# Smaller overflow capacity for the third and fourth expert positions of the MoE, with the padding, folding and matmul views that go with it

A Trainium2 kernel in Tile, reviewed for correctness before it was run.

## The reference

~~~python
import jax, jax.numpy as jnp
from jax import lax
import numpy as np
D_MODEL = 1024
BATCH = 1
SEQ = 512
DEPTH = 2
N_BRANCH = 4
HEAD_DIM = 64
BRANCH_WIDTH = D_MODEL // N_BRANCH
N_HEADS = BRANCH_WIDTH // HEAD_DIM
NORM_EPS = 1e-6
RW_DECAY_LORA = 64
RW_AAA_LORA = 64
RW_GATE_LORA = 128
RW_DECAY_SCALE = 0.606531
RW_LN_EPS = 64e-5
SB_BLOCK = 128
RET_CHUNK = 128
RET_GN_EPS = 1e-5
ROPE_BASE = 10000.0
CONV_WIDTH = 31
CONV_LN_EPS = 1e-5
D_FF = 2816
N_EXPERTS = 8
TOP_K = 2
D_FF_EXPERT = 1408
MOE_BLOCK = 256
RW_IN = 3 * BRANCH_WIDTH + RW_DECAY_LORA + RW_AAA_LORA + RW_GATE_LORA
SB_IN = 3 * BRANCH_WIDTH
RET_IN = 4 * BRANCH_WIDTH
CONV_IN = 2 * BRANCH_WIDTH
N_IN = RW_IN + SB_IN + RET_IN + CONV_IN
MIX_SPLITS = [RW_IN, RW_IN + SB_IN, RW_IN + SB_IN + RET_IN]
RW_SPLITS = [BRANCH_WIDTH, 2 * BRANCH_WIDTH, 3 * BRANCH_WIDTH,
             3 * BRANCH_WIDTH + RW_DECAY_LORA, 3 * BRANCH_WIDTH + RW_DECAY_LORA + RW_AAA_LORA]
kernel_name = "hybrid_rwkv7_stickbreak_retnet_conformer_moe"
def _rmsnorm(x, gain, eps=NORM_EPS):
    x32 = x.astype(jnp.float32)
    y = x32 * lax.rsqrt(jnp.mean(x32 * x32, axis=-1, keepdims=True) + eps)
    return (y * gain).astype(x.dtype)
def _layernorm(x, gain, bias, eps):
    x32 = x.astype(jnp.float32)
    xc = x32 - jnp.mean(x32, axis=-1, keepdims=True)
    var = jnp.mean(xc * xc, axis=-1, keepdims=True)
    return (xc * lax.rsqrt(var + eps) * gain + bias).astype(x.dtype)
def _token_shift(x):
    return jnp.pad(x, ((0, 0), (1, 0), (0, 0)))[:, :-1]
def _split_heads(t):
    return t.reshape(t.shape[0], t.shape[1], N_HEADS, HEAD_DIM)
def _rwkv7_mixer(p, mu, w0, w2, a0, a2, g2, k_k, k_a, r_k, ln_w, ln_b):
    B, S, _ = p.shape
    p = p + (_token_shift(p) - p) * mu
    r, k, v, pw, pa, pg = jnp.split(p, RW_SPLITS, axis=-1)
    w = jnp.exp(-RW_DECAY_SCALE * jax.nn.sigmoid((w0 + jnp.tanh(pw) @ w2).astype(jnp.float32)))
    a = jax.nn.sigmoid(a0 + pa @ a2)
    g = jax.nn.sigmoid(pg) @ g2
    r, k, v, w, a = (_split_heads(t) for t in (r, k, v, w, a))
    kk32 = (k * k_k.reshape(N_HEADS, HEAD_DIM)).astype(jnp.float32)
    kk = kk32 / jnp.maximum(jnp.sqrt(jnp.sum(kk32 * kk32, axis=-1, keepdims=True)), 1e-12)
    k = k * (1.0 + (a - 1.0) * k_a.reshape(N_HEADS, HEAD_DIM))
    def step(state, inp):
        r_t, w_t, k_t, v_t, kk_t, a_t = inp
        sa = jnp.einsum('bhvk,bhk->bhv', state, -kk_t)
        state = (state * w_t[:, :, None, :] + sa[..., None] * (kk_t * a_t)[:, :, None, :]
                 + v_t[..., None] * k_t[:, :, None, :])
        return state, jnp.einsum('bhvk,bhk->bhv', state, r_t)
    seq_first = lambda t: jnp.moveaxis(t.astype(jnp.float32), 1, 0)
    state0 = jnp.zeros((B, N_HEADS, HEAD_DIM, HEAD_DIM), jnp.float32)
    _, y = lax.scan(step, state0, tuple(seq_first(t) for t in (r, w, k, v, kk, a)))
    y = jnp.moveaxis(y, 0, 1)
    y = _layernorm(y, ln_w.reshape(N_HEADS, HEAD_DIM), ln_b.reshape(N_HEADS, HEAD_DIM), RW_LN_EPS)
    y = y + jnp.sum(r * k * r_k, axis=-1, keepdims=True) * v
    return (y.reshape(B, S, BRANCH_WIDTH) * g).astype(p.dtype)
def _stick_breaking_mixer(p, q_norm, k_norm):
    B, S, _ = p.shape
    nb = S // SB_BLOCK
    blocks = lambda t: _split_heads(t).reshape(B, nb, SB_BLOCK, N_HEADS, HEAD_DIM).transpose(0, 3, 1, 2, 4)
    q, k, v = (blocks(t) for t in jnp.split(p, 3, axis=-1))
    q = _rmsnorm(q, q_norm) * (HEAD_DIM ** -0.5)
    k = _rmsnorm(k, k_norm)
    idx = jnp.arange(SB_BLOCK)
    rev_incl = (idx[:, None] >= idx[None, :]).astype(jnp.float32)
    diag_mask = idx[None, :] < idx[:, None]
    acc = jnp.zeros((B, N_HEADS, nb, SB_BLOCK), jnp.float32)
    o = jnp.zeros((B, N_HEADS, nb, SB_BLOCK, HEAD_DIM), jnp.float32)
    for d in range(nb):
        n = nb - d
        z = jnp.einsum('bhnqd,bhnkd->bhnqk', q[:, :, d:], k[:, :, :n]).astype(jnp.float32)
        ls = jax.nn.log_sigmoid(-z)
        if d == 0:
            ls = jnp.where(diag_mask, ls, 0.0)
        cum = jnp.einsum('bhnqk,kj->bhnqj', ls, rev_incl)
        log_a = z + cum + acc[:, :, d:, :, None]
        if d == 0:
            log_a = jnp.where(diag_mask, log_a, -jnp.inf)
        attn = jnp.exp(log_a)
        o = o.at[:, :, d:].add(jnp.einsum('bhnqk,bhnkd->bhnqd', attn.astype(v.dtype), v[:, :, :n]).astype(jnp.float32))
        acc = acc.at[:, :, d:].add(cum[..., 0])
    return o.transpose(0, 2, 3, 1, 4).reshape(B, S, BRANCH_WIDTH).astype(p.dtype)
def _rotary(t):
    S = t.shape[1]
    inv_freq = ROPE_BASE ** (-jnp.arange(0, HEAD_DIM, 2, dtype=jnp.float32) / HEAD_DIM)
    ang = jnp.arange(S, dtype=jnp.float32)[:, None] * inv_freq[None, :]
    cos = jnp.cos(ang)[None, :, None, :].astype(t.dtype)
    sin = jnp.sin(ang)[None, :, None, :].astype(t.dtype)
    t1, t2 = jnp.split(t, 2, axis=-1)
    return jnp.concatenate([t1 * cos - t2 * sin, t1 * sin + t2 * cos], axis=-1)
def _retention_mixer(p, gn_w):
    B, S, _ = p.shape
    dt = p.dtype
    q, k, v, gt = jnp.split(p, 4, axis=-1)
    q = _rotary(_split_heads(q))
    k = _rotary(_split_heads(k)) * (HEAD_DIM ** -0.5)
    v = _split_heads(v)
    nc = S // RET_CHUNK
    chunk = lambda t: t.reshape(B, nc, RET_CHUNK, N_HEADS, HEAD_DIM).transpose(0, 3, 1, 2, 4)
    qc, kc, vc = chunk(q), chunk(k), chunk(v)
    log_gamma = jnp.log(1.0 - 2.0 ** (-5.0 - jnp.arange(N_HEADS, dtype=jnp.float32)))
    idx = jnp.arange(RET_CHUNK, dtype=jnp.float32)
    rel = idx[:, None] - idx[None, :]
    intra_decay = jnp.where(rel >= 0, jnp.exp(jnp.maximum(rel, 0.0) * log_gamma[:, None, None]), 0.0)
    k_decay = jnp.exp((RET_CHUNK - 1 - idx)[None, :] * log_gamma[:, None])
    q_decay = jnp.exp((idx + 1.0)[None, :] * log_gamma[:, None])
    chunk_decay = jnp.exp(RET_CHUNK * log_gamma)
    scores = jnp.einsum('bhcqd,bhckd->bhcqk', qc, kc) * intra_decay[None, :, None].astype(dt)
    intra = jnp.einsum('bhcqk,bhckd->bhcqd', scores, vc)
    kv = jnp.einsum('bhckd,bhcke->cbhde', kc * k_decay[None, :, None, :, None].astype(dt), vc)
    def step(state, kv_c):
        return chunk_decay[None, :, None, None] * state + kv_c, state
    _, state_prev = lax.scan(step, jnp.zeros(kv.shape[1:], jnp.float32), kv.astype(jnp.float32))
    inter = jnp.einsum('bhcqd,cbhde->bhcqe', qc * q_decay[None, :, None, :, None].astype(dt),
                       state_prev.astype(dt))
    o = (intra + inter).transpose(0, 2, 3, 1, 4).reshape(B, S, N_HEADS, HEAD_DIM)
    o = _layernorm(o, gn_w.reshape(N_HEADS, HEAD_DIM), 0.0, RET_GN_EPS)
    return o.reshape(B, S, BRANCH_WIDTH) * jax.nn.silu(gt)
def _conformer_conv_mixer(p, dw, db, ln_w, ln_b):
    u_a, u_b = jnp.split(p, 2, axis=-1)
    u = u_a * jax.nn.sigmoid(u_b)
    u = lax.conv_general_dilated(u, dw[:, None, :].astype(u.dtype), window_strides=(1,),
                                 padding=[(CONV_WIDTH - 1, 0)],
                                 dimension_numbers=('NWC', 'WIO', 'NWC'),
                                 feature_group_count=BRANCH_WIDTH) + db
    return jax.nn.silu(_layernorm(u, ln_w, ln_b, CONV_LN_EPS))
def _swiglu(h, w1, w3, w2):
    return (jax.nn.silu(h @ w1) * (h @ w3)) @ w2
def _moe_ffn(h, router, w1, w3, w2):
    B, S, D = h.shape
    T = B * S
    xt = h.reshape(T, D)
    logits = (xt @ router).astype(jnp.float32)
    top_logit, top_idx = lax.top_k(logits, TOP_K)
    gates = jax.nn.softmax(top_logit, axis=-1)
    n_assign = T * TOP_K
    expert = top_idx.reshape(-1)
    token = jnp.arange(n_assign) // TOP_K
    order = jnp.argsort(expert)
    expert_s, token_s, weight_s = expert[order], token[order], gates.reshape(-1)[order]
    x_s = xt[token_s]
    counts = jnp.bincount(expert, length=N_EXPERTS)
    n_blk = n_assign // MOE_BLOCK
    seg_start = jnp.sort(jnp.concatenate([jnp.arange(n_blk) * MOE_BLOCK, jnp.cumsum(counts)[:-1]]))
    seg_end = jnp.concatenate([seg_start[1:], jnp.array([n_assign], seg_start.dtype)])
    seg_blk = jnp.minimum(seg_start // MOE_BLOCK, n_blk - 1)
    seg_exp = expert_s[jnp.minimum(seg_start, n_assign - 1)]
    def segment(args):
        start, end, blk, e = args
        rows = blk * MOE_BLOCK + jnp.arange(MOE_BLOCK)
        xb = lax.dynamic_slice_in_dim(x_s, blk * MOE_BLOCK, MOE_BLOCK, axis=0)
        yb = _swiglu(xb, w1[e], w3[e], w2[e])
        return jnp.where(((rows >= start) & (rows < end))[:, None], yb, 0.0)
    y_seg = lax.map(segment, (seg_start, seg_end, seg_blk, seg_exp))
    y_s = jax.ops.segment_sum(y_seg, seg_blk, num_segments=n_blk).reshape(n_assign, D)
    out = jax.ops.segment_sum(y_s * weight_s[:, None].astype(y_s.dtype), token_s, num_segments=T)
    return out.reshape(B, S, D)
def setup_inputs(seed: int = 0) -> dict:
    key = jax.random.key(seed)
    ks = iter(jax.random.split(key, 40))
    nrm = lambda shape, scale: scale * jax.random.normal(next(ks), shape, jnp.float32)
    L, C = DEPTH, BRANCH_WIDTH
    nd, nm = (DEPTH + 1) // 2, DEPTH // 2
    return {
        "x": nrm((BATCH, SEQ, D_MODEL), 1.0),
        "norm_mix": 1.0 + nrm((L, D_MODEL), 0.1),
        "w_in": nrm((L, D_MODEL, N_IN), D_MODEL ** -0.5),
        "rw_mu": jax.random.uniform(next(ks), (L, RW_IN), jnp.float32),
        "rw_w0": -1.5 + nrm((L, C), 0.5),
        "rw_w2": nrm((L, RW_DECAY_LORA, C), 0.5 * RW_DECAY_LORA ** -0.5),
        "rw_a0": nrm((L, C), 0.5),
        "rw_a2": nrm((L, RW_AAA_LORA, C), RW_AAA_LORA ** -0.5),
        "rw_g2": nrm((L, RW_GATE_LORA, C), RW_GATE_LORA ** -0.5),
        "rw_k_k": 0.85 + nrm((L, C), 0.1),
        "rw_k_a": 1.0 + nrm((L, C), 0.1),
        "rw_r_k": nrm((L, N_HEADS, HEAD_DIM), 0.1),
        "rw_ln_w": 1.0 + nrm((L, C), 0.1),
        "rw_ln_b": nrm((L, C), 0.01),
        "sb_q_norm": 1.0 + nrm((L, HEAD_DIM), 0.1),
        "sb_k_norm": 1.0 + nrm((L, HEAD_DIM), 0.1),
        "ret_gn": 1.0 + nrm((L, C), 0.1),
        "conv_dw": nrm((L, CONV_WIDTH, C), CONV_WIDTH ** -0.5),
        "conv_b": nrm((L, C), 0.01),
        "conv_ln_w": 1.0 + nrm((L, C), 0.1),
        "conv_ln_b": nrm((L, C), 0.01),
        "w_gate": nrm((L, N_BRANCH, D_MODEL, D_MODEL), D_MODEL ** -0.5),
        "w_branch": nrm((L, N_BRANCH, C, D_MODEL), C ** -0.5),
        "w_out": nrm((L, D_MODEL, D_MODEL), 0.5 * D_MODEL ** -0.5),
        "norm_ffn": 1.0 + nrm((L, D_MODEL), 0.1),
        "ffn_w1": nrm((nd, D_MODEL, D_FF), D_MODEL ** -0.5),
        "ffn_w3": nrm((nd, D_MODEL, D_FF), D_MODEL ** -0.5),
        "ffn_w2": nrm((nd, D_FF, D_MODEL), 0.5 * D_FF ** -0.5),
        "router": nrm((nm, D_MODEL, N_EXPERTS), D_MODEL ** -0.5),
        "moe_w1": nrm((nm, N_EXPERTS, D_MODEL, D_FF_EXPERT), D_MODEL ** -0.5),
        "moe_w3": nrm((nm, N_EXPERTS, D_MODEL, D_FF_EXPERT), D_MODEL ** -0.5),
        "moe_w2": nrm((nm, N_EXPERTS, D_FF_EXPERT, D_MODEL), 0.5 * D_FF_EXPERT ** -0.5),
    }
def reference(x, norm_mix, w_in, rw_mu, rw_w0, rw_w2, rw_a0, rw_a2, rw_g2, rw_k_k, rw_k_a, rw_r_k,
              rw_ln_w, rw_ln_b, sb_q_norm, sb_k_norm, ret_gn, conv_dw, conv_b, conv_ln_w, conv_ln_b,
              w_gate, w_branch, w_out, norm_ffn, ffn_w1, ffn_w3, ffn_w2, router, moe_w1, moe_w3, moe_w2):
    for l in range(DEPTH):
        h = _rmsnorm(x, norm_mix[l])
        p_rw, p_sb, p_ret, p_conv = jnp.split(h @ w_in[l], MIX_SPLITS, axis=-1)
        branches = (
            _rwkv7_mixer(p_rw, rw_mu[l], rw_w0[l], rw_w2[l], rw_a0[l], rw_a2[l], rw_g2[l],
                         rw_k_k[l], rw_k_a[l], rw_r_k[l], rw_ln_w[l], rw_ln_b[l]),
            _stick_breaking_mixer(p_sb, sb_q_norm[l], sb_k_norm[l]),
            _retention_mixer(p_ret, ret_gn[l]),
            _conformer_conv_mixer(p_conv, conv_dw[l], conv_b[l], conv_ln_w[l], conv_ln_b[l]),
        )
        merged = jax.nn.sigmoid(h @ w_gate[l, 0]) * (branches[0] @ w_branch[l, 0])
        for i in range(1, N_BRANCH):
            merged = merged + jax.nn.sigmoid(h @ w_gate[l, i]) * (branches[i] @ w_branch[l, i])
        x = x + merged @ w_out[l]
        h = _rmsnorm(x, norm_ffn[l])
        if l % 2 == 0:
            x = x + _swiglu(h, ffn_w1[l // 2], ffn_w3[l // 2], ffn_w2[l // 2])
        else:
            x = x + _moe_ffn(h, router[l // 2], moe_w1[l // 2], moe_w3[l // 2], moe_w2[l // 2])
    return x
_drawn_inputs = setup_inputs
def setup_inputs(seed=0):
    import zlib
    import numpy as np
    out = dict(_drawn_inputs(seed))
    spreads = {}
    factors = {'rw_w2': 3.309,
     'rw_k_k': 4.449,
     'rw_ln_b': 8.0,
     'sb_q_norm': 3.163,
     'sb_k_norm': 2.965,
     'conv_b': 8.0,
     'conv_ln_b': 8.0}
    for name, (base, spread) in spreads.items():
        noise = np.random.default_rng([zlib.crc32(name.encode()), seed]).standard_normal(out[name].shape)
        drawn = base * np.exp(spread * noise) if base else spread * noise
        out[name] = __import__('jax').numpy.asarray(drawn.astype(out[name].dtype))
    for name, factor in factors.items():
        out[name] = (out[name] * factor).astype(out[name].dtype)
    return out
~~~

## The kernel before

This version passed the check below.

Parts that the change does not touch are left out, as marked.

~~~python
import math
from contextlib import ExitStack
import numpy as np
import concourse.bass as bass
import concourse.tile as tile
from concourse import mybir
F = mybir.dt.float32
R = mybir.dt.float32r
I32 = mybir.dt.int32
U32 = mybir.dt.uint32
AF = mybir.ActivationFunctionType
OP = mybir.AluOpType
AX = mybir.AxisListType
D = 1024
S = 512
KC = D // 128
NL = 2
NBR = 4
HD = 64
CW = 31
DFF = 2816
NE = 8
DFE = 1408
C = 64
NCK = S // C
DECAY = 0.606531
N_IN = 3328
OV = 32
CAP = [128 + OV] * 4 + [128] * 4
NREST = 3
MRAW, MSPL = 5, 4
PORD = [4, 0, 5, 1, 6, 2, 3, 7]
NROW = S + 192
ARENA = 34
WRAW, WSPL = 3, 6
XO = 3
SBN = (4096, 4096)
def _layout(specs):
    off, o = {}, 0
    for name, n in specs:
        off[name] = (o, n)
        o += n
    return off, o
CST, NCST = _layout([
    ("ident", 128), ("ones", 128), ("bones", 128), ("sbneg", 128),
    ("rwm", 128), ("kdec", 4), ("gam", 2),
    ("iota", 193), ("tris", 128), ("rev8", NE), ("tokid", 4), ("rstart", NE * 3), ("trash", 2), ("ntrash", 2),
    ("cos", S), ("sin", S), ("dec", 4 * 128), ("qdec", 2 * 128),
])
NCST_ON = CST["cos"][0]
PAR, NPAR = _layout([
    ("mu", 8), ("w0", 2), ("a0", 2), ("k_k", 2), ("k_a", 2), ("r_k", 2), ("ln_w", 2), ("ln_b", 2),
    ("sbq", 1), ("sbk", 1), ("gn", 2), ("dw", 2 * CW), ("cb", 2), ("clw", 2), ("clb", 2),
    ("nmix", KC), ("nffn", KC),
])
def constants():
    c = np.zeros((128, NCST), np.float32)
    def put(name, v):
        o, n = CST[name]
        c[:, o:o + n] = np.asarray(v, np.float32).reshape(128, n)
    i = np.arange(128)
    put("ident", np.eye(128))
    put("bones", (i[:, None] // 64) == (i[None, :] // 64))
    put("ones", np.ones((128, 128)))
    put("sbneg", np.where(i[:, None] > i[None, :], 0.0, -1e30))
    j = np.arange(64)
    rm = np.concatenate([j[:, None] <= j[None, :], j[:, None] < j[None, :]], 1)
    put("rwm", np.concatenate([rm, rm], 0))
    lg = np.log(1.0 - 2.0 ** (-5.0 - np.arange(4.0)))
    rel = i[None, :] - i[:, None]
    dec = np.where(rel >= 0, np.exp(np.maximum(rel, 0) * lg[:, None, None]), 0.0) * 0.125
    put("dec", dec.transpose(1, 0, 2))
    put("kdec", np.exp((127 - i)[:, None] * lg[None, :]) * 0.125)
    head = np.stack([i // 64, 2 + i // 64], 1)
    put("gam", np.exp(128 * lg)[head])
# ... lines 76 to 82 left out
    put("iota", np.tile(np.arange(193.0), (128, 1)))
    put("tris", i[:, None] < i[None, :])
    put("rev8", np.tile((7.0 - np.arange(NE)) / 1024, (128, 1)))
    put("tokid", i[:, None] + 128.0 * np.arange(4))
    start = np.array(CAP)[:, None] + 128 * np.arange(NREST)
    put("rstart", np.tile(start.reshape(-1), (128, 1)))
    put("trash", S + i[:, None] + 128.0 * np.arange(2))
    put("ntrash", -(S + i[:, None] + 128.0 * np.arange(2)))
    return c
class Clock:
    G = 64
    WARM = 3400.0
# ... lines 95 to 184 left out
SETS = {AF.Exp: "natural_log_exp_and_others", AF.Ln: "natural_log_exp_and_others",
        AF.Sigmoid: "sigmoid_and_others", AF.Tanh: "sigmoid_and_others",
        AF.Silu: "silu_and_others", AF.Sqrt: "sqrt_and_others"}
class Arena:
    W = 1024
# ... lines 190 to 196 left out
    def alloc(self, cols, dt):
# ... lines 198 to 215 left out
        if self.dt[i] != dt:
            self.tile[i] = self.turn(self.pool.tile([128, self.W], dt, name=f"s{i}", tag=f"s{i}", bufs=1), f"s{i}", 1)
# ... lines 218 to 249 left out
WAIT = 4
PRIO = ([2, 4, 1, 3], [2, 4, 1, 3])
LIMS = ([5000.0, 8000.0, 8500.0, 2500.0, 2500.0], [3500.0, 8000.0, 6500.0, 2500.0, 1500.0, 12000.0])
SLACK = (100.0, 100.0)
NOW = -1.0
DRES = (1024, 4096)
RUN = 2
# ... lines 257 to 259 left out
class Trunk:
    def __init__(self, tc, ins, stack):
# ... lines 262 to 271 left out
        pool = lambda name, **kw: stack.enter_context(tc.tile_pool(name=name, bufs=1, **kw))
# ... lines 273 to 276 left out
        self.cst = self.cp.tile([128, NCST_ON], F, name="cst")
        self.gains = self.cp.tile([128, NL, 2, KC], F, name="gains")
        self._eps = {}
        self.uv = self.cp.tile([128, NCK, 2, 2, HD], F, name="uv")
        self.gc = self.cp.tile([128, 2, NCK], F, name="gc")
# ... lines 282 to 287 left out
    def dram(self, shape, dt, name, **k):
        t = self.dp.tile(shape, dt, name=name, **k)
# ... lines 290 to 292 left out
    def known(self, x):
        return x.space != bass.MemoryType.DRAM or x.name in self.inner
    def turn(self, tile, tag, bufs):
        i = self.turns[tag] = self.turns.get(tag, -1) + 1
        self.clock.alias[tile.name] = f"{tag}:{i % bufs}"
        return tile
    def preload(self, func):
# ... lines 300 to 371 left out
    def ps(self, tag="mx", shape=(128, S)):
        n = {"mm": 3, "mx": 3, "po": 2}[tag]
        return self.turn(self.pp.tile(list(shape), F, name=tag, tag=tag, bufs=n), tag, n)
    def eps(self, v):
        if v not in self._eps:
            t = self.cp.tile([128, 1], F, name=f"eps{len(self._eps)}")
# ... lines 378 to 392 left out
    def layer_params(self, l):
        nc = self.nc
        t = lambda name, shape: self.cp.tile(shape, F, name=name, tag=name, bufs=1)
# ... lines 396 to 413 left out
    def rwkv(self, out):
        m, mm, v, g, a = self.m, self.mm, self.v, self.g, self.a
        P = self.rwp
        ident, bones = self.c("ident"), self.c("bones")
        HS = [slice(0, 64), slice(64, 128)]
# ... lines 419 to 426 left out
        for j in range(2):
            sl = slice(j * 128, (j + 1) * 128)
            ps = self.ps()
            mm(ps, self.lora[0:64, 0, sl], tw[0:64])
            t = m(S)
            a(t[:], ps, AF.Sigmoid, bias=self.p("w0", j))
            sig.append(t)
            ps = self.ps()
            mm(ps, self.lora[64:128, 0, sl], P[6][64:128])
            t = m(S)
            a(t[:], ps, AF.Sigmoid, bias=self.p("a0", j))
# ... lines 438 to 447 left out
        UV = self.uv
        Msb = self.f2[:].rearrange("p (b q t) -> p b q t", b=2, t=128)
        GC = self.gc
        bon = []
        for j in range(2):
# ... lines 453 to 499 left out
            BK = m(NCK, 2, C)
# ... lines 501 to 527 left out
            vl = m(128)
            a(vl[:, 0:64], vv[:, S - 64:S], AF.Copy)
            a(vl[:, 64:128], vv[:, 0:64], AF.Copy)
            yield
            for c0 in (0, 4):
                ps = self.ps(shape=(128, 4, 128))
                for i in range(4):
                    c = c0 + i
                    self.tr(ps[:, i, :], vl[:] if c == NCK - 1 else vv[:, c * C:c * C + 128], ident)
                a(UV[0:64, c0:c0 + 4, j, 1, :], ps[0:64, :, 64:128], AF.Copy)
                if c0 == 0:
                    v.tensor_copy(UV[64:128, 1:5, j, 0, :], ps[64:128, :, 0:64])
# ... lines 540 to 543 left out
                for i in range(4):
                    self.tr(ps[:, i, :], bk[:, c0 + i].rearrange("p x t -> p (x t)"), ident)
                a(BKt[j][:, c0:c0 + 4], ps.rearrange("p i (h d) -> p i h d", h=2), AF.Copy)
                yield
            vl.free()
            vv.free()
            bk.free()
        Q = 2 * NCK
        dma = self.load
        d1 = self.dram([2, 2, 32, Q, 32], F, name="d1", tag="d1", bufs=1)
        L, X, tmp = m(32, 32), m(32, 32), m(32, 32)
        self.res = 2048
# ... lines 556 to 565 left out
        TT = m(Q, 64)
# ... lines 567 to 576 left out
        v.tensor_copy(tmp[0:64], X[0:64].rearrange("p t c -> p c t"))
        d2 = self.dram([2, Q, 32, 32], F, name="d2", tag="d2", bufs=1)
        d3 = self.dram([2, 2, Q, 32, 32], F, name="d3", tag="d3", bufs=1)
        dma(d2.rearrange("b q t c -> (b q) t c"), X[0:32])
        dma(d3.rearrange("k b q c t -> (k b q) c t"), tmp[0:64])
        TX = m(2, Q, 32)
# ... lines 583 to 590 left out
        SV = [m(NCK, 2, HD) for _ in range(2)]
        self.res = 1024
        for hb in range(2):
            for j in range(2):
                g.memset(SV[j][HS[hb], 0, hb, :], 0.0)
                a(SV[j][HS[1 - hb], :, hb, :], UV[HS[1 - hb], :, j, hb, :], AF.Copy)
        yield
        LO, HI = [slice(0, 32), slice(64, 96)], [slice(32, 64), slice(96, 128)]
        for hb in range(2):
            lo, hi = LO[hb], HI[hb]
            ps = self.ps(shape=(128, Q, 32))
            for q in range(Q):
                mm(ps[hi, q, :], Msb[lo, hb, q, 96:128], T11[lo, q, :])
            v.tensor_copy(X21[hi], ps[hi])
        yield
        for hb in range(2):
            lo, hi = LO[hb], HI[hb]
            ps = self.ps(shape=(128, Q, 32))
            for q in range(Q):
                mm(ps[lo, q, :], X21[hi, q, :], TT[hi, q, 32:64])
            v.tensor_copy(TT[lo, :, 32:64], ps[lo])
            for j in range(2):
                a(Msb[HS[hb], hb, j * NCK:(j + 1) * NCK, 64:128], RA[j][HS[hb], 1], AF.Copy)
        for t in RA:
            t.free(1)
# ... lines 616 to 651 left out
        for j in range(2):
# ... lines 653 to 666 left out
            gg = m(S)
            a(gg[:], pg, AF.Copy)
            if j == 1:
                sgm.free()
# ... lines 671 to 677 left out
    def headnorm(self, y, ps, eps):
        m, mm, v, a = self.m, self.mm, self.v, self.a
        u = m(S)
        a(u[:], ps, AF.Copy)
        yield
        p2 = self.ps()
# ... lines 684 to 711 left out
    def sb_evac(self, c, ps):
        t = self.m(S)
        self.a(t[:], ps, AF.Copy)
        self.sbp[c] = t
    def sb(self, out):
        vt = self.m(4, 256)
        P = self.sbp
# ... lines 719 to 732 left out
        for j in range(2):
            po = self.ps("po")
            heads = []
            for segs in ([(2, 0), (0, 384)], [(3, 0)], [(1, 0)]):
                yield from self.need(SBN[self.l])
                heads.append(self.start(self.sb_chunk(j, segs, po, vt), PRIO[self.l][1]))
                yield
            yield from self.join(heads)
            y = self.m(S)
            self.v.tensor_copy(y[:], po)
            P[j].free()
            P[2 + j].free()
            out.append(y)
        vt.free()
    def sb_chunk(self, j, segs, po, vt):
        mm, v, a = self.mm, self.v, self.a
        B, qn, kn = 128, self.sbp[j], self.sbp[2 + j]
# ... lines 750 to 758 left out
        for hb in range(2):
            blk = lambda t, lo, hi: t[:, lo * B:hi * B].rearrange("p (k t) -> p k t", t=B)
            v.tensor_tensor(blk(z[:, hb], d[0], nb), blk(pz[hb], d[0], nb),
                            self.c("sbneg").unsqueeze(1).to_broadcast([128, nb - d[0], B]), op=OP.add)
            a(z[:, hb, 0:d[0] * B], pz[hb][:, 0:d[0] * B], AF.Copy)
        flat = lambda t: t[:].rearrange("p h n -> p (h n)")
        a(flat(ab), flat(z), AF.Abs)
        a(flat(ab), flat(ab), AF.Exp, scale=-1.0)
        a(flat(ab), flat(ab), AF.Ln, bias=self.eps(1.0))
        v.tensor_scalar(flat(rl), flat(z), 0.0, None, op0=OP.max)
        yield
        for hb in range(2):
            for b, o in segs:
                c = rl[:, hb, o:o + (b + 1) * B][:, ::-1]
                v.tensor_tensor_scan(c, c, ab[:, hb, o:o + (b + 1) * B][:, ::-1], 0.0, op0=OP.add, op1=OP.add)
        v.tensor_sub(flat(z), flat(z), flat(rl))
        rl.free()
        a(flat(z), flat(z), AF.Exp)
        yield
        for hb in range(2):
            pt = self.ps(shape=(128, nb, B))
            for k in range(nb):
                self.tr(pt[:, k, :], z[:, hb, k * B:(k + 1) * B], self.c("ident"))
            a(ab[:, hb], pt.rearrange("p k t -> p (k t)"), AF.Copy)
        z.free()
        yield
        for b, o in segs:
            for k in range(b + 1):
                for hb in range(2):
                    h = 2 * j + hb
                    mm(po[hb * 64:hb * 64 + 64, b * B:(b + 1) * B], vt[:, k, h * 64:(h + 1) * 64],
                       ab[:, hb, o + k * B:o + (k + 1) * B], start=(k == 0), stop=(k == b))
        ab.free()
    def ret_evac(self, c, ps):
# ... lines 793 to 798 left out
        else:
            self.a(t[:], ps, AF.Copy)
        self.retp[c] = t
    def const(self, name, *shape):
# ... lines 803 to 816 left out
    def ret(self, out):
        m, mm, v, g, a = self.m, self.mm, self.v, self.g, self.a
        P = self.retp
        NB, B = 4, 128
# ... lines 821 to 824 left out
        HS = [slice(0, 64), slice(64, 128)]
        for j in range(2):
# ... lines 827 to 835 left out
            vt, kt, qd = m(NB, 128), m(NB, 128), m(S)
            self.tok(P[4 + j][:], lambda ps: a(vt[:], ps, AF.Copy))
            P[4 + j].free()
            def ev(ps):
# ... lines 840 to 846 left out
            for hb in range(2):
                ps = self.ps(shape=(128, NB, B))
                for c in range(NB):
                    sl = slice(c * B, (c + 1) * B)
                    mm(ps[:, c, :], k[HS[hb], sl], q[HS[hb], sl])
                t = m(NB, B)
                v.tensor_tensor(t[:], ps, dec[:, 2 * j + hb, :].unsqueeze(1).to_broadcast([128, NB, B]), op=OP.mult)
# ... lines 854 to 870 left out
            yield
            po = self.ps()
            for c in range(NB):
                sl = slice(c * B, (c + 1) * B)
                for hb in range(2):
                    mm(po[HS[hb], sl], vt[:, c, HS[hb]], sc[hb][:, c, :], start=(c == 0), stop=False)
            for c in range(1, NB):
                sl = slice(c * B, (c + 1) * B)
                for hb in range(2):
                    mm(po[HS[hb], sl], st[HS[hb], c, :], qd[HS[hb], sl], start=False, stop=(c == NB - 1))
            for t in [vt, qd, st] + sc:
                t.free()
            y = m(S)
            yield from self.headnorm(y, po, 1e-5)
            while 6 + j not in P:
                yield
# ... lines 887 to 899 left out
    def conv(self, out):
# ... lines 901 to 930 left out
        for j in range(2):
# ... lines 932 to 934 left out
            out.append(acc[j])
    def split(self, hi, lo, src):
        self.a(hi, src, AF.Copy)
        self.v.tensor_sub(lo, src, hi.bitcast(F))
    def halves(self, y, later=False):
        t = self.pair()
        self.a(t[:, 0], y[:], AF.Copy)
        def low():
            self.v.tensor_sub(t[:, 1], y[:], t[:, 0].bitcast(F))
# ... lines 944 to 956 left out
    def load_to(self, n):
        while self.nld < min(n, len(self.units)):
            src, cols = self.units[self.nld]
            raw = self.wp.tile([128, 1024], F, name="wraw", tag="wraw", bufs=WRAW)
# ... lines 961 to 964 left out
    def load_half(self, h):
        src = self.units[0][0]
        if h == 0:
            raw = self.raws[0] = self.wp.tile([128, 1024], F, name="wraw", tag="wraw", bufs=WRAW)
            self.turn(raw, "wraw", WRAW)
            self.nld = 1
        sl = slice(h * 512, h * 512 + 512)
        self.load(self.raws[0][:, sl], src[:, sl], "sp")
    def lows(self):
        for f in self.low:
            f()
        self.low = []
    def split_one(self):
# ... lines 978 to 980 left out
        t = [self.turn(self.wp.tile([128, 512], R, name=x, tag=x, bufs=WSPL), x, WSPL)[:, 0:c1 - c0]
             for x in ("whi", "wlo")]
        self.a(t[0], src, AF.Copy)
        def low():
            self.v.tensor_sub(t[1], src, t[0].bitcast(F))
# ... lines 986 to 999 left out
    def block(self, u, k, last):
# ... lines 1001 to 1007 left out
        if last:
            self.gone.add(h)
            self.wts.pop(h)
            while self.rel in self.gone:
                self.rel += 1
        sl = slice(k % 4 * 128, k % 4 * 128 + 128)
        return t[0][:, sl], t[1][:, sl]
    def mm3(self, ps, w, x, first=True, last=True):
        n = len(w)
# ... lines 1017 to 1053 left out
    def meansq(self):
# ... lines 1055 to 1057 left out
        r = self.cp.tile([128, 4], F, name="rstd", tag="rstd", bufs=2)
# ... lines 1059 to 1064 left out
    def norm(self, gain):
# ... lines 1066 to 1076 left out
        bc = self.m(S)
        self.a(bc[:], ps.rearrange("p b t -> p (b t)"), AF.Copy)
        dg.free()
        self.bc = bc
# ... lines 1081 to 1088 left out
        self.h = h
    def drop(self, bufs):
        for t in bufs:
            t.free()
    def start_norm(self, gain):
# ... lines 1094 to 1098 left out
    def hgroup(self, evac):
# ... lines 1100 to 1105 left out
        def ev(ps):
# ... lines 1107 to 1114 left out
            return False
        return self.group(w, self.xk(self.gx), ev, ("mm", "mm", "mm", "po", "po")[(g - self.g0) % 5])
    def end_norm(self):
        while self.ng in self.gens:
# ... lines 1119 to 1121 left out
    PARTS = {0: [6, 7, 0, 1, 2, 3, 4, 5], 1: [8, 10, 12, 9, 11, 13], 2: [14, 16, 18, 15, 17, 19, 20, 21],
             3: [24, 25, 22, 23]}
    SEQ = "i0 i2 i3 i1 g2 g3 g0 g1".split()
    LAG = 4
    EARLY = 3
    def all_units(self):
        I = self.ins
# ... lines 1129 to 1165 left out
    def gate_part(self, l, i):
# ... lines 1167 to 1170 left out
        def sigm(t, ps):
            if self.aset == SETS[AF.Sigmoid]:
                self.a(t[:], ps, AF.Sigmoid)
            else:
                self.a(t[:], ps, AF.Copy)
                raw.append(t)
        for f in range(KC + self.LAG):
# ... lines 1178 to 1272 left out
    def ffn(self, l, xs):
        self.start_norm(self.gains[:, l, 1])
        gs = {}
        def up(f):
            sl = self.m(S)
            self.hgroup(lambda ps: self.a(sl[:], ps, AF.Silu))
            self.slot()
            def ev(ps):
                self.v.tensor_mul(sl[:], sl[:], ps)
                gs[f] = self.halves(sl, True)
            self.hgroup(ev)
            self.slot()
# ... lines 1285 to 1303 left out
    def run(self):
        nc, tc = self.nc, self.tc
        self.stall = []
        self.f2 = self.cp.tile([128, KC * S], F, name="f2")
        self.xt = self.f2[:].rearrange("p (k t) -> p k t", k=KC)
        with ExitStack() as s0:
            s0.enter_context(tc.manual_schedule())
            xs = self.dram([128, KC, S], F, name="xs")
            pool = lambda st, name: st.enter_context(tc.tile_pool(name=name, bufs=1, reuse_waits="tile"))
            with ExitStack() as s1:
# ... lines 1314 to 1319 left out
                self.rt = self.cp.tile([128, KC, NE], F, name="rt")
# ... lines 1321 to 1342 left out
                for l in range(NL):
                    self.layer_params(l)
                    self.mixers(l, self.ins["xt"] if l == 0 else xs)
                    if l % 2 == 0:
                        self.z32 = self.cp.tile([128, 4 * NE], F, name="z32")
# ... lines 1348 to 1361 left out
    def moe_front(self):
# ... lines 1363 to 1372 left out
        z.free()
        self.lps = self.ps("po", (128, 4, NE))
        self.mm(self.lps.rearrange("p b e -> p (b e)"), self.c("ident"), self.z32, stop=False)
    LATE = 3
# ... lines 1377 to 1390 left out
    def moe_tokens(self, k, xg=None):
        x, sl = self.xt[:, k, :], slice(k * 128, (k + 1) * 128)
        pt = [self.ps(shape=(128, 4, 128))] + ([self.ps("mm", (128, 4, 128))] if xg else [])
        for ps, src in zip(pt, (x, xg)):
# ... lines 1395 to 1397 left out
        xb = x.rearrange("p (b t) -> p b t", b=4)
        self.a(xa[:], pt[0], AF.Copy)
        if xg:
            self.a(xb, pt[1], AF.Copy)
            xg.free()
        else:
            self.v.tensor_tensor(xb, pt[0], self.gbc[:, sl].unsqueeze(1).to_broadcast([128, 4, 128]), op=OP.mult)
        for dst, t, eng in ((self.out, xa[:], "sp" if xg else "pool"), (self.xd, xb, "pool")):
            self.load(dst[0:S, sl].rearrange("(b p) d -> p b d", p=128), t, eng)
        xa.free()
    def moe_route(self):
        nc, mm = self.nc, self.mm
        box, at = self.uv[:].rearrange("p a b c d -> p (a b c d)"), [0]
        def t(name, shape, dt=F):
            if name in ("rkp", "V", "toti"):
                return self.cp.tile(shape, dt, name=name)
# ... lines 1414 to 1420 left out
        tt, io8 = self.v.tensor_tensor, self.c("iota")[:, 0:NE]
        flat = lambda x: x.rearrange("p b e -> p (b e)")
        B3, B4, S2 = [128, 4, NE], [128, 4, NE, NE], [128, NE, NE]
        late = iter(self.late)
# ... lines 1425 to 1437 left out
        pc = self.ps(shape=(128, 5, NE))
        mm(flat(pc), self.c("ones"), flat(mk))
        ps = self.ps(shape=(128, 4, NE))
        mm(flat(ps), self.c("tris"), flat(mk[:, 0:4]), stop=False)
        for b in range(3):
            mm(ps[:, b + 1:4], self.c("ones"), mk[:, b].unsqueeze(1).to_broadcast([128, 3 - b, NE]), start=False,
# ... lines 1444 to 1459 left out
        self.v.tensor_reduce(self.rk0, big[:, :, 0], axis=AX.X, op=OP.add)
        self.O0 = self.moe_O(lambda name, *shape: t(name, [128, *shape]), self.rk0, CAP[p0])
        yield
        self.expert = lambda p: nc.sync.value_load(exi[0:1, p:p + 1], min_val=0, max_val=NE - 1)
# ... lines 1464 to 1513 left out
    def moe_O(self, new, rk, n):
        O = new("O", 4, n)
# ... lines 1516 to 1519 left out
    def moe_slots(self, new, O, V, n, put, gather=True):
        nc = self.nc
        for i, (s0, m) in enumerate(((0, min(n, 128)), (128, n - 128))):
# ... lines 1523 to 1527 left out
            t = lambda name, shape, dt=F: self.cp.tile(shape, dt, name=f"{name}{i}", tag=f"{name}{i}", bufs=2)
# ... lines 1529 to 1540 left out
            put.append((ix, v, xg, m))
    def moe_T(self, src, n, m, hi, lo):
        per = 4
        for k0 in range(0, n, per):
            k1 = min(n, k0 + per)
            ps = self.ps(shape=(128, per, m))
            for k in range(k0, k1):
                self.tr(ps[:, k - k0, :], src[0:m, k * 128:(k + 1) * 128], self.c("ident")[0:m, 0:m])
            self.split(hi[:, k0:k1, :], lo[:, k0:k1, :], ps[:, 0:k1 - k0, :])
    FQ = [(0, 4), (4, 8), (8, 11)]
    FB = [(0, 4), (4, 8), (8, 11)]
    PAIRS = [(0, 2), (2, 4), (4, 6), (6, 8), (8, 10), (10, 11)]
    KS = [(0, 4), (4, 8)]
    KS0 = [(0, 2), (2, 4), (4, 6), (6, 8)]
    UNIT = 2048
# ... lines 1556 to 1575 left out
    def m_load(self, n):
        while self.nld < min(n, len(self.units)):
            src, cols = self.units[self.nld]
            raw = self.wp.tile([128, self.UNIT], F, name="mraw", tag="mraw", bufs=MRAW)
# ... lines 1580 to 1583 left out
            self.nld += 1
    def m_high(self, n):
        while self.nsp < min(n, len(self.units)):
            self.m_load(self.nsp + 1)
            cols = self.units[self.nsp][1]
            raw = self.raws.pop(self.nsp)[:, 0:cols]
            t = [self.turn(self.wp.tile([128, self.UNIT], R, name=x, tag=x, bufs=MSPL), x, MSPL) for x in ("mhi", "mlo")]
            self.a(t[0][:, 0:cols], raw, AF.Copy)
            self.lows.append((t[1][:, 0:cols], raw, t[0][:, 0:cols].bitcast(F)))
            self.wts[self.nsp] = t
            self.nsp += 1
    def m_low(self, n):
        while self.nlo < min(n, self.nsp):
            self.v.tensor_sub(*self.lows.pop(0))
            self.nlo += 1
    def m_split(self, n):
        self.m_high(n)
        self.m_low(n)
    def m_weight(self):
        u = self.nuse
        self.nuse += 1
        self.m_load(u + MRAW)
        self.m_high(u + MSPL)
        self.m_low(u + MSPL - 1)
        return self.wts.pop(u)
    def after(self, n, f):
        left = [n]
        def g():
            left[0] -= 1
            return True if left[0] >= 0 else f()
        return g
    def stream(self, ps, po, x, O, blocks, cols, w, first, last, slot=lambda: None):
        mm, n = self.mm, len(blocks) - 1
        hi, lo = ([t[:, i * cols:(i + 1) * cols] for i in range(n + 1)] for t in w)
        for i, k in enumerate(blocks):
            mm(ps, x[0][:, k], hi[i], start=first and i == 0, stop=False)
            mm(ps, x[1][:, k], hi[i], start=False, stop=False)
            if O is not None and i < n:
                mm(po[0:2 * OV], O[:, k], hi[i], start=first and i == 0, stop=False)
        slot()
        for i, k in enumerate(blocks):
            mm(ps, x[0][:, k], lo[i], start=False, stop=last and i == n)
            if O is not None:
                mm(po[0:OV], O[:, k, 0:OV], lo[i], start=False, stop=False)
        if O is not None:
            mm(po[0:2 * OV], O[:, blocks[-1]], hi[n], start=False, stop=last)
    def fold(self, po, n):
        t = self.mt("fold", [OV, 512], bufs=2)[:, 0:n]
        self.a(t, po[OV:2 * OV], AF.Copy)
        self.v.tensor_add(t, t, po[0:OV])
        return t
    def mt(self, name, shape, dt=F, bufs=1):
        return self.turn(self.wp.tile(shape, dt, name=name, tag=name, bufs=bufs), name, bufs)
    def moe_new(self, name, *shape):
        if name == "O":
            return self.mt("O", [128, 4, 128 + OV])[:, :, 0:shape[-1]]
        o = 2048 + int(name[2]) * 1024
        return self.f2[:, o:o + 1024]
    def moe_first(self, p, put):
        n = CAP[p]
        O = self.O0
        H = [self.mt(x, [128, KC, 128], R) for x in ("hh", "hl")]
        for k0 in range(0, KC, 2):
            ps = self.ps(shape=(128, 2, n))
            for k in range(2):
                x = self.xt[:, k0 + k, :].rearrange("p (b d) -> p b d", b=4)
                for b in range(4):
                    self.mm(ps[:, k, :], x[:, b, :], O[:, b, :], start=(b == 0), stop=(b == 3))
            sl = slice(k0, k0 + 2)
            self.split(H[0][:, sl], H[1][:, sl], ps)
            yield
        slots = []
        put.append((slots, H))
        yield
        self.moe_slots(self.moe_new, O, self.V[:, :, p, :], n, slots, False)
        yield
    def moe_prep(self, p, put):
        slots = []
        O = self.moe_O(self.moe_new, self.rkp[:, :, p], CAP[p])
        yield 5000.0
        self.moe_slots(self.moe_new, O, self.V[:, :, p, :], CAP[p], slots)
        yield 16000.0
        if len(slots) == 1:
            H = [self.mt(n, [128, KC, 128], R) for n in ("hh", "hl")]
            for k0 in (0, 4):
                self.moe_T(slots[0][2][:, k0 * 128:], 4, 128, H[0][:, k0:], H[1][:, k0:])
                yield
        else:
            H = [self.mt("hw", [128, KC, 2, CAP[p]], R, 2)]
            for _, v, xg, m in slots:
                self.a(xg[0:m], xg[0:m], AF.Identity, scale=v[0:m, 2:3])
            yield 6000.0
            for k0 in range(0, KC, 2):
                ps = self.ps(shape=(128, 2, CAP[p]))
                for k in range(2):
                    for i, (_, _, xg, m) in enumerate(slots):
                        self.tr(ps[:, k, 128 * i:128 * i + m], xg[0:m, (k0 + k) * 128:(k0 + k + 1) * 128],
                                self.c("ident")[0:m, 0:m])
                self.split(H[0][:, k0:k0 + 2, 0], H[0][:, k0:k0 + 2, 1], ps)
                if k0 % 4 == 2:
                    yield
        put.append((slots, H))
    def moe_up(self, H, g, r, todo, ks):
        def turn(f0, f1, gm):
            self.moe_T(gm, f1 - f0, 128, g[0][:, f0:f1], g[1][:, f0:f1])
        for q, (f0, f1) in enumerate(self.FQ):
            n = (f1 - f0) * 128
            gm = self.mt("gm", [128, 512], bufs=2)[:, 0:n]
            for j in range(2):
                ps = self.ps("mm")[:, 0:n]
                for k0, k1 in ks:
                    self.m_unit(range(k0, k1), ps, None, H, None, n, k0 == 0, k1 == KC)
                    if k1 < KC:
                        self.slot()
                ks = self.KS
                def ev(j=j, ps=ps, gm=gm):
                    if j == 0:
                        self.a(gm, ps, AF.Silu, scale=r())
                    else:
                        self.v.scalar_tensor_tensor(gm, ps, r(), gm, op0=OP.mult, op1=OP.mult)
                self.pending.append(ev)
                self.slot()
                if j == 0:
                    for f in todo:
                        f()
                    todo.clear()
            todo.append(lambda f0=f0, f1=f1, gm=gm: turn(f0, f1, gm))
    def moe_up_wide(self, X, g, n):
        flat = lambda k: X[:, k].rearrange("p a s -> p (a s)")
        for f0, f1 in self.PAIRS:
            m = f1 - f0
            h, u = (self.mt(x, [128, 2, 128 + OV], bufs=2)[:, 0:m, 0:n] for x in ("hg", "hu"))
            for j in range(2):
                acc = [self.ps("po" if j and m == 2 else "mm")[:, 0:2 * n] for _ in range(m)]
                w = self.m_weight()
                hi, lo = ([t[:, i * 128:(i + 1) * 128] for i in range(KC * m)] for t in w)
                def high(k):
                    for c, ps in enumerate(acc):
                        self.mm(ps, hi[k * m + c], flat(k), start=(k == 0), stop=(k == KC - 1))
                for k in range(KC - 1):
                    high(k)
                self.slot()
                for k in range(KC):
                    for c, ps in enumerate(acc):
                        self.mm(ps[:, 0:n], lo[k * m + c], X[:, k, 0], start=False, stop=False)
                high(KC - 1)
                def ev(acc=acc, t=(h, u)[j]):
                    for c, ps in enumerate(acc):
                        self.a(t[:, c], ps[:, n:2 * n], AF.Copy)
                        self.v.tensor_add(t[:, c], t[:, c], ps[:, 0:n])
                def last(u=u, f0=f0, f1=f1):
                    hi = g[:, f0:f1, 0:n]
                    self.a(hi, u, AF.Copy)
                    self.v.tensor_sub(g[:, f0:f1, 192:320], u[:, :, 0:128], hi[:, :, 0:128].bitcast(F))
                    self.v.tensor_sub(g[:, f0:f1, 160:32 + n], u[:, :, 128:n], hi[:, :, 128:n].bitcast(F))
                if j == 0:
                    self.pending += [ev, self.after(1, lambda h=h: self.a(h, h, AF.Silu))]
                else:
                    self.pending += [ev, self.after(1, lambda u=u, h=h: self.v.tensor_tensor(u, u, h, op=OP.mult)),
                                     self.after(3, last)]
                self.slot()
    def m_unit(self, blocks, ps, po, x, O, cols, first, last):
        self.stream(ps, po, x, O, blocks, cols, self.m_weight(), first, last, self.slot)
    def moe_expert(self, p, slots, H, fill, ks):
        ov = CAP[p] > 128
        nf = DFE // 128
        def val(i, m, f):
            if not slots:
                fill()
            return slots[i][1][0:m, f:f + 1]
        w = lambda i, m=128: val(i, m, 1)
        todo = []
        if ov:
            gw = self.mt("g", [128, nf, 2 * (128 + OV)], R)
            self.moe_up_wide(H[0], gw, CAP[p])
            g, O = [gw[:, :, a:a + 128] for a in (0, 192)], gw[:, :, 128:192]
        else:
            gw = self.mt("g", [128, nf, 2 * (128 + OV)], R)
            g, O = [gw[:, :, a:a + 128] for a in (0, 192)], None
            self.moe_up(H, g, lambda: val(0, 128, 2), todo, ks)
        y = [self.mt(f"y{i}", [128, D]) for i in range(1 + ov)]
        acc = [(self.ps("mm"), self.ps("po") if ov else None) for _ in range(2)]
        for i, (f0, f1) in enumerate(self.FB):
            for d, (ps, po) in enumerate(acc):
                self.m_unit(range(f0, f1), ps, po, g, O, 512, i == 0, i == len(self.FB) - 1)
                if i == len(self.FB) - 1:
                    def ev(ps=ps, po=po, sl=slice(d * 512, (d + 1) * 512)):
                        self.a(y[0][:, sl], ps, AF.Identity, scale=w(0))
                        if ov:
                            self.v.tensor_scalar(y[1][0:OV, sl], self.fold(po, 512), w(1, OV), None, op0=OP.mult)
                    self.pending.append(ev)
                self.slot()
                if d and i == 0:
                    for f in todo:
                        f()
                    todo.clear()
        def send():
            for t, (ix, _, _, m) in zip(y, slots):
                self.scatter(t, ix, m)
        self.pending.append(send)
    def scatter(self, y, ix, m):
        self.nc.gpsimd.indirect_dma_start(self.out, bass.IndirectOffsetOnAxis(ap=ix[0:m, 0:1], axis=0), y[0:m], None,
                                          bounds_check=NROW - 1, oob_is_err=True, compute_op=OP.add)
    def moe(self):
        route = self.route
        self.units, self.nld, self.nsp, self.nuse, self.parts = self.moe_units(self.e0, ks=self.KS0), 0, 0, 0, []
        self.raws, self.wts, self.lows, self.nlo = {}, {}, [], 0
        put = []
        first = self.moe_first(PORD[0], put)
        self.m_load(MRAW)
        for p in PORD[1:]:
            self.units += self.moe_units(self.expert(p), CAP[p] > 128)
        for i in range(4):
            next(first)
            if i:
                self.m_split(i)
            else:
                for _ in range(3):
                    next(route)
        next(first)
        def fill():
            next(first)
            self.pending.append(lambda: next(route))
        for i, p in enumerate(PORD):
            slots, H = put.pop()
            if i + 1 < NE:
                g = self.start(self.moe_prep(PORD[i + 1], put), 5)
            self.moe_expert(p, slots, H, fill, self.KS if i else self.KS0)
            self.finish(g)
        self.slot()
    def moe_rest(self):
        nc, tc, mo = self.nc, self.tc, self.mo
        tile_ = lambda name, shape, dt=F: mo.tile(shape, dt, name=name, tag=name, bufs=1)
        own = lambda name, *shape: tile_(name, [128, *shape])
        def block(e, rk, V):
            slots = []
# ... lines 1820 to 1826 left out
            def weights():
                src, n = next(units)
                raw, hi, lo = tile_("rraw", [128, self.UNIT]), tile_("rhi", [128, self.UNIT], R), tile_("rlo", [128, self.UNIT], R)
                nc.sync.dma_start(raw[:, 0:n], src)
                self.split(hi[:, 0:n], lo[:, 0:n], raw[:, 0:n])
                return hi, lo
            def unit(blocks, ps, x, cols, first, last):
                self.stream(ps, None, x, None, blocks, cols, weights(), first, last)
            self.moe_T(xg, KC, 128, x[0], x[1])
            for f0, f1 in self.FQ:
                n, sl = (f1 - f0) * 128, slice(f0 * 128, f1 * 128)
                pr = [self.ps("mm")[:, 0:n] for _ in range(2)]
                for ps in pr:
                    for k0, k1 in self.KS:
                        unit(range(k0, k1), ps, x, n, k0 == 0, k1 == KC)
                self.a(gm[:, sl], pr[0], AF.Silu, scale=v[:, 2:3])
                self.v.scalar_tensor_tensor(gm[:, sl], pr[1], v[:, 2:3], gm[:, sl], op0=OP.mult, op1=OP.mult)
            self.moe_T(gm, nf, 128, g[0], g[1])
            acc = [self.ps("mm") for _ in range(2)]
# ... lines 1846 to 1913 left out
def kernel(**inputs):
# ... lines 1915 to 1918 left out
    ins = {k: nc.dram_tensor(k + "_d", v.shape, F, kind="ExternalInput").ap() for k, v in arrays.items()}
    out = nc.dram_tensor("out_d", [NROW, D], F, kind="ExternalOutput").ap()
# ... lines 1921 to 1925 left out
~~~

## The change

The capacity of positions 2 and 3 in `CAP` drops from 160 to 144 slots, so their overflow part has 16 rows instead of 32 and the wide up-projections stream fewer columns. Buffers keep the 160-slot shape and are viewed at the current capacity, so one set of tags serves both sizes. The down-projection still uses a 64-column stationary block. The unused columns of `g` are therefore cleared first, and only the live rows are folded, scaled and scattered.

~~~diff
--- before.py
+++ after.py
@@ -25,9 +25,9 @@
 NCK = S // C
 DECAY = 0.606531
 N_IN = 3328
 OV = 32
-CAP = [128 + OV] * 4 + [128] * 4
+CAP = [128 + OV] * 2 + [128 + OV // 2] * 2 + [128] * 4
 NREST = 3
 MRAW, MSPL = 5, 4
 PORD = [4, 0, 5, 1, 6, 2, 3, 7]
 NROW = S + 192
@@ -1626,12 +1626,12 @@
             if O is not None:
                 mm(po[0:OV], O[:, k, 0:OV], lo[i], start=False, stop=False)
         if O is not None:
             mm(po[0:2 * OV], O[:, blocks[-1]], hi[n], start=False, stop=last)
-    def fold(self, po, n):
-        t = self.mt("fold", [OV, 512], bufs=2)[:, 0:n]
-        self.a(t, po[OV:2 * OV], AF.Copy)
-        self.v.tensor_add(t, t, po[0:OV])
+    def fold(self, po, m):
+        t = self.mt("fold", [OV, 512], bufs=2)[0:m]
+        self.a(t, po[OV:OV + m], AF.Copy)
+        self.v.tensor_add(t, t, po[0:m])
         return t
     def mt(self, name, shape, dt=F, bufs=1):
         return self.turn(self.wp.tile(shape, dt, name=name, tag=name, bufs=bufs), name, bufs)
     def moe_new(self, name, *shape):
@@ -1668,9 +1668,9 @@
             for k0 in (0, 4):
                 self.moe_T(slots[0][2][:, k0 * 128:], 4, 128, H[0][:, k0:], H[1][:, k0:])
                 yield
         else:
-            H = [self.mt("hw", [128, KC, 2, CAP[p]], R, 2)]
+            H = [self.mt("hw", [128, KC, 2, 128 + OV], R, 2)[:, :, :, 0:CAP[p]]]
             for _, v, xg, m in slots:
                 self.a(xg[0:m], xg[0:m], AF.Identity, scale=v[0:m, 2:3])
             yield 6000.0
             for k0 in range(0, KC, 2):
@@ -1708,9 +1708,8 @@
                         f()
                     todo.clear()
             todo.append(lambda f0=f0, f1=f1, gm=gm: turn(f0, f1, gm))
     def moe_up_wide(self, X, g, n):
-        flat = lambda k: X[:, k].rearrange("p a s -> p (a s)")
         for f0, f1 in self.PAIRS:
             m = f1 - f0
             h, u = (self.mt(x, [128, 2, 128 + OV], bufs=2)[:, 0:m, 0:n] for x in ("hg", "hu"))
             for j in range(2):
@@ -1718,9 +1717,9 @@
                 w = self.m_weight()
                 hi, lo = ([t[:, i * 128:(i + 1) * 128] for i in range(KC * m)] for t in w)
                 def high(k):
                     for c, ps in enumerate(acc):
-                        self.mm(ps, hi[k * m + c], flat(k), start=(k == 0), stop=(k == KC - 1))
+                        self.mm(ps.rearrange("p (a s) -> p a s", a=2), hi[k * m + c], X[:, k], start=(k == 0), stop=(k == KC - 1))
                 for k in range(KC - 1):
                     high(k)
                 self.slot()
                 for k in range(KC):
@@ -1754,8 +1753,10 @@
         w = lambda i, m=128: val(i, m, 1)
         todo = []
         if ov:
             gw = self.mt("g", [128, nf, 2 * (128 + OV)], R)
+            for o in (128, 160) if CAP[p] < 128 + OV else ():
+                self.g.memset(gw[:, :, o + CAP[p] - 128:o + OV].bitcast(F), 0.0)
             self.moe_up_wide(H[0], gw, CAP[p])
             g, O = [gw[:, :, a:a + 128] for a in (0, 192)], gw[:, :, 128:192]
         else:
             gw = self.mt("g", [128, nf, 2 * (128 + OV)], R)
@@ -1769,9 +1770,10 @@
                 if i == len(self.FB) - 1:
                     def ev(ps=ps, po=po, sl=slice(d * 512, (d + 1) * 512)):
                         self.a(y[0][:, sl], ps, AF.Identity, scale=w(0))
                         if ov:
-                            self.v.tensor_scalar(y[1][0:OV, sl], self.fold(po, 512), w(1, OV), None, op0=OP.mult)
+                            m = CAP[p] - 128
+                            self.v.tensor_scalar(y[1][0:m, sl], self.fold(po, m), w(1, m), None, op0=OP.mult)
                     self.pending.append(ev)
                 self.slot()
                 if d and i == 0:
                     for f in todo:
~~~

## The check

The check is the build for the chip, then a run in the instruction-level simulator with its race detector on. The run must end, and the outputs must be finite and agree with the reference within bounds. The ways it can end:

A. it passes
B. a data race: two accesses to the same memory (SBUF, PSUM or DRAM) that nothing orders, a PSUM bank conflict among them
C. a semaphore race: a wait that different increments can meet, or an increment or clear that is not ordered with a wait and can change what the wait sees
D. deadlock or hang: instructions wait on each other for ever, whether the build finds the cycle, the simulator stops, or the run times out
E. NaN or inf turns up in an output or on the way
F. wrong values: finite, but they differ from the reference by more than the check allows
G. a read of memory that was never written or still holds another tile's data, or an access out of bounds
H. the build refuses the kernel: no space, an operand or instruction that the hardware rules do not allow, or a check of the builder such as low-precision accumulation
I. the chip stops the program with an error

## The review, before the run

**Capacity bookkeeping.** `CAP` becomes 160, 160, 144, 144, then four of 128. `rstart` is derived from `CAP`, so overflow blocks start at 144 and reach 144+384=528, past 512. A third expert with more than 144 tokens goes to the rest path and loses none. `CAP[p] > 128` and `ov` stay true at 144. The visible loop of `moe_slots` gives `m = n - 128 = 16`, and `scatter(t, ix, m)` uses that same m. The trash rows still have room. Safe.

**H and the up-projection.** `hw` keeps [128, 8, 2, 160] and is viewed at 144. The transposes fill PSUM columns 0:128 and 128:144, and `split` reads exactly [128, 2, 144]. `X[:, k]` can no longer be flattened (middle step 160, inner count 144), and the new matmul takes it as [128, 2, 144]. Its output is viewed as `"p (a s) -> p a s"`: 288 fp32, one bank. The routing code already passes a 3-D output and a 3-D moving operand to `mm`. The low product lands on `ps[:, 0:n]`, the same columns as half a=0. Safe.

**Layout of g.** The 320 columns are high main 0:128, high overflow 128:160, low overflow 160:192 and low main 192:320. At n=144, `last` writes 0:144, 192:320 and `160:32 + n` = 160:176. The gaps are 144:160 and 176:192. The loop over `(128, 160)` clears `o+16:o+32`, which is exactly those two. `O = gw[:, :, 128:192]` is then fully written for all 11 f-blocks, so there is no NaN and no unwritten read. PSUM rows 16:32 and 48:64 become zero and are not read.

**Ordering.** The memset is now the first write of the single `g` slot for positions 2 and 3. It waits for the previous expert's down matmuls, all emitted before `moe_expert` returned. Pending `ev` and `send` closures do not touch `g`. Pool waits only on earlier work, so no cycle appears. Tile orders the memset before the matmuls that read `O`. The memset shares no bytes with the ACT and DVE writes.

**Fold and output.** ACT reads `po[32:48]` into rows 0:16, then `po[0:16]` is added. The scale is `w(1, 16)`, and `y[1][0:16]` is written and scattered. The only visible caller of `fold` passes the new meaning of its argument. Numerics are unchanged: same high/low products, with zeros in the padding.

**Least trusted place:** `self.g.memset(gw[:, :, ...].bitcast(F), 0.0)`. `gw` is a float32r tile, and `O` is the stationary operand of float32r matmuls. Every other visible writer of an R tile writes through R: `split`, `split_one`, `m_high`/`m_low`, `halves`, `last`. The existing `.bitcast(F)` uses on R tiles are reads.

`Arena.alloc` makes a new tile when the dtype changes (`if self.dt[i] != dt`) instead of viewing one tile both ways. The Trainium skill's DMA page counts a copy into a float32r destination as a cast.

A builder that demands rounded producers for float32r operands would see a plain float32 memset feeding these matmuls. It need not care that zero is already exact. The visible code has no precedent for a float32 write into bytes that a float32r matmul reads. The simulator would compute correct values, so the only danger here is refusal at build. A zero tile copied into the gaps with an R output would avoid the question.

Nothing else stays open: SBUF and PSUM footprints do not grow, and every partition range starts at 0 or 32.

A 0.43, B 0.02, C 0.01, D 0.02, E 0.01, F 0.03, G 0.02, H 0.45, I 0.01

Forecast: H

## The result

The version passed the check. It also gave the right result on a Trainium2 chip.

## Which parts matter

Each of these was run through the same check:

- the change without its part at lines 1630 to 1633 (from `def fold(self, po, n):`) of the kernel before: was refused by the build ("AssertionError: activation free size mismatch: AP[0] has 32 elements per partition, AP[1] has 512 elements per partition /   line 1775, in ev: self.v.tensor_scalar(y[1][0:m, sl], self.fold(po, m), w(1, m), None, op0=OP.mult) /   line 1632, in fold: self.a(t, po[OV:2 * OV], AF.Copy)")
- the change without its part at lines 1758 to 1773 (from `self.moe_up_wide(H[0], gw, CAP[p])`) of the kernel before: was refused by the build ("IndexError: slice (Some(0), Some(512), None) for dimension 0 is out of range [0, 32] for [32, 512] /   line 1774, in moe_expert: self.slot() /   line 312, in slot: if f() is True:")

## Why

**The clear of the unused columns of `g`.** This was the disputed place: `self.g.memset(gw[:, :, o + CAP[p] - 128:o + OV].bitcast(F), 0.0)` writes float32 zeros into a float32r tile that float32r matmuls then read. The build accepted it, and the values came out right in the simulator and on a chip. The products of these zeros land in PSUM rows 16:32 and 48:64, which nothing reads, so the right values do not test them. So the builder has no rule that refuses this write. Zero also needs no rounding: the Trainium skill's page "VectorE: DVE Perf Modes" has a zero memset issued in another dtype with the same bytes.

**The columns add up.** At n = 144, `last` writes 0:144, then 192:320, then `160:32 + n`, which is 160:176. The memset covers 144:160 and 176:192. Together these are all 320 columns, with no overlap, so the order of memset and `last` does not matter for values. Tile orders both before the matmuls that read `O = gw[:, :, 128:192]`. The memset precedes `self.moe_up_wide(H[0], gw, CAP[p])` in code order, and the tile's slot follows the previous expert's matmuls.

Without the memset, `O` would include bytes that this tile never wrote. The simulator would be expected to refuse that read, although PSUM rows 16:32 and 48:64 are never used afterwards. This was not run alone.

**The fold.** High overflow sits in PSUM rows 0:32 and low overflow in rows 32:64, because the stationary block is still 64 columns wide. `self.a(t, po[OV:OV + m], AF.Copy)` therefore keeps its start at 32 and shortens only its length. A slip to `po[m:2 * m]` would read rows 16:32 at m = 16. Those rows are zero, so the low correction would be lost if the build took a start at row 16 (not run).

**Signature and caller must move together.** Two runs decide this:
- With the old `fold`, the new call passes a row count where a column count is expected. The build reports 32 elements against 512. The 32 shows that the trip had m = 32, an overflow position of capacity 160.
- With the old caller, `fold(po, 512)` slices rows 0:512 of a [32, 512] tile and is refused as out of range.

Both refusals come from the mismatched meaning of the argument. The second run also lacks the memset, but it stops before it can say anything about it.

**The up-projection.** `hw` is now allocated at 160 and viewed at `CAP[p]`, so the two halves of `X[:, k]` are 160 apart with 144 read from each. The matmul takes `X[:, k]` as it stands and views the output with `ps.rearrange("p (a s) -> p a s", a=2)`. That output is 288 fp32 columns, within one bank. The low product still goes to `ps[:, 0:n]`, and the evacuation adds `ps[:, n:2 * n]` to `ps[:, 0:n]`. Keeping the flattening `"p a s -> p (a s)"` would ask for one step over a range with a gap (not run).

**Capacity.** `rstart` is computed from `CAP`, so the later blocks of positions 2 and 3 begin at 144, 272 and 400 and reach 528, past all 512 tokens. A constant left at 160 would have skipped ranks 144 to 159 (not run).

**Not settled.** No run isolates the memset, the `hw` view or the matmul view. Nothing shows whether the inputs put more than 144 tokens on position 2 or 3, so the route into the rest path at 144 may not have been exercised.

## On a chip

This version also ran right on a Trainium2 chip, so for those inputs the float32 zeros under float32r matmuls did not disturb the outputs in silicon; the PSUM rows they produce are not read. The time cost of the added Pool memset is not shown: the Trainium skill's page "SBUF — State Buffer" says that GpSimd shares a port pair with VectorE, and one engine can block the other there.

## The review in hindsight

The forecast was wrong. The step that failed is: "A builder that demands rounded producers for float32r operands would see a plain float32 memset feeding these matmuls." That such a builder check applies to a memset was assumed, and no printed line supports it.

Its support was an analogy. The sentence on float32r casts concerns DMAs, where a dtype change needs a particular queue; the memset is an engine instruction whose output view is plainly float32. The line from `Arena.alloc` shows how slots are managed, not what the builder forbids. The lack of an earlier float32 write into an R tile is not a prohibition either.

What the code did show was the explicit `.bitcast(F)` on the write and a constant of zero, whose bits survive any rounding. The review itself noted that zero is exact, yet still put 0.45 on refusal, 0.02 above passing.

Nothing in the runs contradicts the rest: the column map of `g`, the rows read by `fold`, the [128, 2, 144] views and the rest path starting at 144. Those steps pointed to a pass.

## What to carry to other kernels

When a capacity shrinks but buffers and matmul blocks keep the old width, list the column ranges of every writer and check that their union covers what the matmul reads. When a helper's argument changes meaning, from columns to rows here, check definition and every caller together; either half alone was refused at build. Do not turn a dtype rule for DMAs into a rule for a memset of zeros: the build accepted zeros that a memset wrote through a float32 view of a float32r tile. That covers a memset of zeros whose products are not read; float32 values other than zero were not tried.
